# A change to a kernel

A Trainium2 kernel in raw Bass. Each change is traced through the code before it is run; then its result is given, and at the end why.

## The inputs

From the reference program:

~~~python
D_MODEL = 1024
BATCH = 1
SEQ = 256
DEPTH = 1
F32 = jnp.float32
RMS_EPS = 1e-6
N_ATTN_HEADS = 8
ATTN_HEAD_DIM = 64
ATTN_W = N_ATTN_HEADS * ATTN_HEAD_DIM
IDX_HEADS = 16
IDX_DIM = 32
IDX_Q = IDX_HEADS * IDX_DIM
TOPK_MAX = 256
Q_BLOCK = 64
N_BUCKETS = 32
MAX_DISTANCE = 128
RWKV_HEADS = 8
RWKV_HEAD = 64
RWKV_W = RWKV_HEADS * RWKV_HEAD
DECAY_LORA = 64
ICLR_LORA = 64
GATE_LORA = 128
RWKV_IN = 3 * RWKV_W + DECAY_LORA + ICLR_LORA + GATE_LORA
GN_EPS = 64e-5
RWKV_START = 3 * ATTN_W + IDX_Q + IDX_DIM + IDX_HEADS
N_IN = RWKV_START + RWKV_IN + 2 * D_MODEL
IN_SPLITS = (ATTN_W, 2 * ATTN_W, 3 * ATTN_W, 3 * ATTN_W + IDX_Q,
             3 * ATTN_W + IDX_Q + IDX_DIM, RWKV_START,
             RWKV_START + RWKV_IN, RWKV_START + RWKV_IN + D_MODEL)
RWKV_SPLITS = (RWKV_W, 2 * RWKV_W, 3 * RWKV_W, 3 * RWKV_W + DECAY_LORA,
               3 * RWKV_W + DECAY_LORA + ICLR_LORA)
N_EXPERTS = 64
N_GROUPS = 8
TOPK_GROUPS = 4
MOE_TOPK = 8
EXPERT_FF = 256
def setup_inputs(seed=0):
    out = dict(first_inputs(seed))
    for name, value in second_inputs(seed + 1).items():
        if name != "x":
            out[name + "_2"] = value
    return out
def setup_inputs(seed=0):
    import zlib
    import numpy as np
    out = dict(_drawn_inputs(seed))
    spreads = {}
    factors = {'k_k': 5.738,
     'k_a': 5.149,
     'lnx_g': 5.054,
     'lnx_b': 5.701,
     'ev_norm_2': 2.919,
     'diff_lq1_2': 8.0,
     'diff_subln_2': 5.138,
     'mla_g_cq_2': 8.0,
     'mla_g_ckv_2': 8.0,
     'od_norm_2': 6.136,
     'xa_norm_2': 8.0,
     'xa_mem_norm_2': 8.0,
     'final_norm_2': 2.819}
    for name, (base, spread) in spreads.items():
        noise = np.random.default_rng([zlib.crc32(name.encode()), seed]).standard_normal(out[name].shape)
        drawn = base * np.exp(spread * noise) if base else spread * noise
        out[name] = jnp.asarray(drawn.astype(out[name].dtype))
    for name, factor in factors.items():
        out[name] = (out[name] * factor).astype(out[name].dtype)
    return out
~~~

## The kernel

This version passes the check below. Parts that the changes do not touch are left out, as marked.

~~~python
import math
from contextlib import ExitStack
import numpy as np
import concourse.bass as bass
from concourse import mybir
F32 = mybir.dt.float32
FR = mybir.dt.float32r
I32 = mybir.dt.int32
ACT = mybir.ActivationFunctionType
ALU = mybir.AluOpType
AX = mybir.AxisListType
P = 128
S = 256
TT = S // P
D = 1024
DC = D // P
DH = 64
QH = 8
# ... lines 19 to 21 left out
C = 64
NC = S // C
NE = 64
FF = 256
EC = FF // P
CAP = 64
FIXED, WIDE, WHOLE, TWINS, UNITS = 4, 4, 28, 16, 46
NOVF = UNITS // 2
NBLK = FIXED + WIDE + WHOLE + TWINS + NOVF
GRP = 8
LEAD = GRP - FIXED
# ... lines 33 to 35 left out
BIG = 1.0e30
TAKEN = -3.0e38
DECAY = math.exp(-0.5)
# ... lines 39 to 44 stand in the diff
_at = 0
for _name, _rows in COLS:
    COL[_name] = _at
# ... lines 48 to 68 left out
BLOCKS = block_order()
# ... lines 70 to 75 left out
def first_rows():
    rows, n = [], 0
    for kind, i in BLOCKS:
# ... lines 79 to 106 left out
    for n, (kind, i) in enumerate(BLOCKS):
        for half in range(2):
# ... lines 109 to 134 left out
class Stage:
    def __init__(self, nc, name):
        self.nc, self.name = nc, name
        self.ctx = ExitStack()
# ... lines 139 to 148 left out
        for sem in self.sems:
# ... lines 150 to 152 left out
    def sbuf(self, name, shape, dtype=F32):
        return self.ctx.enter_context(self.nc.sbuf_tensor(f"{self.name}_{name}", shape, dtype))
    def sem(self, name):
        sem = self.ctx.enter_context(self.nc.semaphore(f"{self.name}_{name}"))
        self.sems.append(sem)
        return sem
    def block(self):
        return self.nc.Block()
class Chain:
    def __init__(self, eng, sem):
        self.eng, self.sem, self.n = eng, sem, 0
    def step(self, ins):
        self.n += 1
        ins.then_inc(self.sem, 1)
        self.eng.wait_ge(self.sem, self.n)
        return ins
class Weights:
    def __init__(self, nc, ctx):
        self.slots = ctx.enter_context(nc.sbuf_tensor("weight_ring", [P, RING, SLOT], F32))
        self.landed = [ctx.enter_context(nc.semaphore(f"weights_landed_{i}")) for i in range(RING)]
        self.filled = ctx.enter_context(nc.semaphore("banks_filled"))
        self.n_filled = 0
        self.done_at = {}
        self.items = []
        self.index = {}
        self.issued = 0
        self.chosen = self.chosen_ready = None
        self.chosen_seen = False
        self.held = self.expert = None
    def plan(self, stage, key, source, chunks, cols):
        self.index[key] = len(self.items)
        self.items.append((stage, source, chunks, cols))
    def view(self, key):
        n = self.index[key]
        _, _, chunks, cols = self.items[n]
# ... lines 188 to 191 left out
    def load(self, sp, n):
        _, source, chunks, cols = self.items[n]
        if n >= RING:
            sp.wait_ge(self.filled, self.done_at[n - RING])
        dst = self.slots[:, n % RING, 0:chunks * cols].rearrange("p (c n) -> p c n", c=chunks)
# ... lines 197 to 208 left out
class Hybrid:
    def __init__(self, nc, dram, out):
        self.nc, self.dram, self.out = nc, dram, out
        self.ctx = ExitStack()
        self.layer, self.scan, self.mixing, self.shifts = ExitStack(), ExitStack(), ExitStack(), ExitStack()
        self.psum = self.ctx.enter_context(nc.psum_tensor("psum", [P, 8, 512], F32))
        self.w = Weights(nc, self.ctx)
        self.fetched = [self.ctx.enter_context(nc.semaphore(f"rows_{i}_fetched")) for i in range(8)]
# ... lines 217 to 220 left out
    def plan_weights(self):
        d, w = self.dram, self.w
        def wide(stage, name, src, rows_by_chunk, c0, ncols, step=None):
            rows = src.shape[0]
            nk = rows // P
            step = step or SLOT // nk
            how = "(c p) n -> p c n" if rows_by_chunk else "(p c) n -> p c n"
            for i in range(0, ncols, step):
                n = min(step, ncols - i)
                w.plan(stage, (name, i // step), src.rearrange(how, p=P)[:, :, c0 + i:c0 + i + n], nk, n)
        z = d["w_in"][0]
        ada = d["ada_w"][0].rearrange("(p c) n -> p c n", p=P)
# ... lines 233 to 243 stand in the diff
        wide("z", "w_v", z, False, W_V, 512)
        wide("z", "w_iq", z, False, W_IQ, 512)
# ... lines 246 to 251 left out
        wide("moe", "sh_gate", d["sh_gate"][0], False, 0, FF)
        wide("moe", "sh_up", d["sh_up"][0], False, 0, FF)
        wide("moe", "sh_down", d["sh_down"][0], True, 0, D)
        def expert(s, h, name, how, chunks, cols):
            kind, i = BLOCKS[s]
# ... lines 257 to 284 left out
        for i in range(2):
            stage = f"layer{i}"
# ... lines 287 to 294 left out
    def weight_loads(self, block, name):
# ... lines 296 to 299 left out
        done = set(names[:names.index(name) + 1]) if name in names else self.finished
# ... lines 301 to 313 left out
    def products(self, name, units):
# ... lines 315 to 326 left out
        with Stage(nc, name) as st:
            filled, base = w.filled, w.n_filled
            drained = {"act": st.sem("drained_by_act"), "dve": st.sem("drained_by_dve")}
            steps = {"act": st.sem("act_steps"), "dve": st.sem("dve_steps")}
            n = {"act": 0, "dve": 0}
            done = {}
# ... lines 333 to 345 left out
            def halves(t, item):
                _, _, chunks, cols = w.items[w.index[items[item]]]
# ... lines 348 to 364 left out
            with nc.Block() as block:
# ... lines 366 to 388 left out
                def drains(eng, who):
                    chain = Chain(eng, steps[who])
                    upto = splits(eng, who)
                    if first_split < len(items):
                        for i, (a, b) in enumerate(parts):
                            if who == "act":
                                nc.scalar.activation(oh[:, a:b], operand[:, a:b], ACT.Copy).then_inc(op_high, 1)
# ... lines 396 to 400 left out
                    for i, u in enumerate(units):
                        upto(u["item"] + 1)
                        if u["engine"] == who:
                            eng.wait_ge(filled, base + i + 1)
                            if u["order"] > 1:
                                eng.wait_ge(drained[who], u["order"] - 1)
                            u["drain"](eng, self.psum[:, i % BANKS, :], chain).then_inc(drained[who], 1)
# ... lines 408 to 413 left out
    def start(self):
        nc, d, w, ps = self.nc, self.dram, self.w, self.psum
# ... lines 416 to 418 left out
        self.ident = K("identity", [P, P])
# ... lines 420 to 423 left out
        self.rwT = K("rwkv_out", [P, 4, S], self.mixing)
        self.blockones = K("head_block_ones", [P, P], self.mixing)
# ... lines 426 to 430 left out
        self.pair = K("pair_masks", [P, 2, C], self.scan, "right")
        self.restart = K("chunk_restart", [P, S], self.scan, "right")
# ... lines 433 to 438 stand in the diff
            c1, gain = st.sbuf("c_silu", [P, DC]), st.sbuf("gain", [P, DC])
            stat, sq = st.sbuf("stat", [P, 8]), st.sbuf("square", [P, TT, D])
            diag, factor = st.sbuf("diagonal", [P, TT, P]), st.sbuf("factor", [P, S])
            m4, cols = st.sbuf("modulation_rows", [P, 512]), st.sbuf("modulation_columns", [P, 2, DC])
            (c_landed, ident_landed, x_landed, gain_landed, bias_landed, strict_landed, rows_landed) = (st.sem(x) for x in (
                "c_landed", "identity_landed", "x_landed", "gain_landed", "bias_landed", "strict_landed", "rows_landed"))
            (silu, repeated, x_turned, rows_turned, rows_copied, half_sum, summed, rooted, diag_made, spread, m4_made, cols_turned, cols_made,
             steps, normed, act_done) = (st.sem(x) for x in (
# ... lines 447 to 459 left out
            base = w.n_filled
# ... lines 461 to 463 left out
            with nc.Block() as block:
                self.weight_loads(block, "mod1")
                @block.scalar
                def _(act):
                    act.dma_start(c1[:], d["c"][0].rearrange("(p c) -> p c", p=P)).then_inc(c_landed, 16)
                    act.dma_start(self.ident[:], d["c_ident"]).then_inc(ident_landed, 16)
                    for t in range(TT):
                        act.dma_start(self.x[:, t, :], d["x"][0, t * P:(t + 1) * P, :]).then_inc(x_landed, 16)
                    act.dma_start(self.brow[:], d["ada_b"][0].rearrange("(j n) -> j n", n=512)).then_inc(bias_landed, 16)
# ... lines 473 to 477 left out
                    nc.scalar.activation(sq[:, 1, :], self.x[:, 1, :], ACT.Square, accum_out=stat[:, 1:2]).then_inc(half_sum, 1)
# ... lines 479 to 481 left out
                    nc.scalar.activation(stat[:, 2:4], stat[:, 0:2], ACT.Sqrt).then_inc(rooted, 1)
                    for name, n in COLS:
                        src = d[name]
                        src = src[0] if name != "r_k" else src[0].rearrange("h e -> (h e)")
                        act.dma_start(rows[COL[name]:COL[name] + n, :], src.rearrange("(r p) -> r p", p=P)).then_inc(rows_landed, 16)
# ... lines 487 to 490 left out
                    for c in range(4, DC):
                        nc.scalar.activation(self.hT[:, c, :], self.hT[:, c, :], ACT.Identity, bias=cols[:, 0, c:c + 1],
                                             scale=cols[:, 1, c:c + 1]).then_inc(act_done, 1)
                    act.wait_ge(act_done, 4)
                @block.tensor
                def _(pe):
# ... lines 497 to 505 left out
                    for k in range(DC):
                        self.matvec(pe, ("mod1", k), 4, k)
                        if k == 4:
                            pe.wait_ge(diag_made, TT)
                            pe.wait_ge(strict_landed, 16)
# ... lines 511 to 523 stand in the diff
                @block.vector
                def _(dve):
                    v, ch = nc.vector, Chain(dve, steps)
                    dve.wait_ge(ident_landed, 16)
                    v.tensor_copy(self.pick[:], self.ident[0:12, 0:12].unsqueeze(2).to_broadcast([12, 12, 32])).then_inc(repeated, 1)
                    dve.wait_ge(silu, 1)
                    v.tensor_copy(self.c32[:], c1[:].unsqueeze(2).to_broadcast([P, DC, 32])).then_inc(repeated, 1)
# ... lines 531 to 537 left out
                    for t in range(TT):
                        v.tensor_scalar(diag[:, t, :], self.ident[:], stat[:, 2 + t:3 + t], None, ALU.mult).then_inc(diag_made, 1)
                    dve.wait_ge(spread, 1)
                    ch.step(v.tensor_copy(factor[:], ps[:, 5, 0:S]))
                    dve.wait_ge(x_turned, 1)
                    for b in range(4):
                        v.tensor_tensor(self.hT[:, 2 * b:2 * b + 2, :], ps[:, b, :].rearrange("p (c s) -> p c s", c=2),
                                        factor[:].unsqueeze(1).to_broadcast([P, 2, S]), ALU.mult).then_inc(normed, 1)
                    dve.wait_ge(normed, 4)
                    dve.wait_ge(w.filled, base + DC)
# ... lines 548 to 554 stand in the diff
                    for c in range(4):
                        ch.step(v.tensor_scalar(self.hT[:, c, :], self.hT[:, c, :], cols[:, 1, c:c + 1], cols[:, 0, c:c + 1],
                                                ALU.mult, ALU.add))
                    dve.wait_ge(rows_turned, 1)
                    v.tensor_copy(self.col[:], ps[:, 7, 0:NCOL]).then_inc(rows_copied, 1)
                    dve.wait_ge(rows_copied, 1)
    def matvec(self, pe, key, bank, k):
# ... lines 562 to 575 stand in the diff
        return self.col[p0:p1, at:at + 1]
    def count_unit(self, j, layer=0):
        w = self.w
        w.n_filled += 1
        w.done_at[w.index[(("xa_wkv", layer), j)]] = w.n_filled
        return w.n_filled
    def norm(self, name, x, dst, gain_dram, modulate=None, out_dram=None, tokens=None, normed=None, also=None):
        nc = self.nc
        with Stage(nc, name) as st:
            g = st.sbuf("gain", [P, D])
            y = st.sbuf("normed", [P, TT, D]) if normed is None else normed
            done = tokens if tokens is not None else y
            stat = st.sbuf("stat", [P, 8])
            landed, stored = st.sem("gain_landed"), st.sem("stored")
            half_sum, summed, rooted, ready, turned = (st.sem(s) for s in ("half_summed", "summed", "rooted", "ready", "turned"))
            drained, steps = {"act": st.sem("drained_by_act"), "dve": st.sem("drained_by_dve")}, st.sem("dve_steps")
            with nc.Block() as block:
                self.weight_loads(block, name)
                def drain(eng, who, copy):
                    for b in range(0 if who == "dve" else 1, 4, 2):
                        eng.wait_ge(turned, b + 1)
                        copy(dst[:, 2 * b:2 * b + 2, :],
                             self.psum[:, b, :].rearrange("p (c s) -> p c s", c=2)).then_inc(drained[who], 1)
                    eng.wait_ge(drained[who], 2)
                @block.scalar
                def _(act):
                    act.dma_start(g[:], gain_dram.partition_broadcast(P)).then_inc(landed, 16)
# ... lines 603 to 607 left out
                    nc.scalar.activation(stat[:, 2:4], stat[:, 0:2], ACT.Sqrt).then_inc(rooted, 1)
                    if out_dram is not None:
                        for t in range(TT):
                            act.wait_ge(ready, t + 1)
                            act.dma_start(out_dram[:, t, :], y[:, t, :]).then_inc(stored, 16)
# ... lines 613 to 651 left out
    def hold(self, bank, n):
        for _ in range(n):
            self.nc.tensor.matmul(self.psum[:, bank, 0:S], self.ident[:, :], self.strict[:, 0, :], start=True, stop=True)
    def norm_twice(self, loads, early):
        nc, ps, d = self.nc, self.psum, self.dram
        x, dst = self.x, self.hT
        with Stage(nc, "ev_norm") as st:
            g, gc, ge = st.sbuf("gain", [P, D]), st.sbuf("gain_columns", [P, DC]), st.sbuf("even_gain_columns", [P, DC])
            y, sq, stat = st.sbuf("gained", [P, TT, D]), st.sbuf("square", [P, D]), st.sbuf("stat", [P, 16])
# ... lines 661 to 733 left out
    def to_features(self, key, item_chunks, actT, nk, m0, dst, engine, first=True, last=True, func=None, cols=P):
# ... lines 735 to 745 left out
    def to_tokens(self, key, actT, nk, c0, ncols, dst, engine, first=True, last=True):
# ... lines 747 to 771 left out
        for nm, dst in (("w_q", self.qT), ("w_k", self.kT)):
# ... lines 773 to 779 left out
    def rwkv(self):
        nc = self.nc
        with ExitStack() as keep:
            def T(name, shape):
                return keep.enter_context(nc.sbuf_tensor("rw_" + name, shape, F32))
            SC = [P, 4, S]
            gate, bonus, A, R, V, yT = (T(n, SC) for n in ("gate", "bonus", "A", "R", "V", "yT"))
# ... lines 787 to 795 left out
    def rwkv_prepare(self, gate, bonus, A, B, K, R, V, t1, pend):
        nc, col, w, ps = self.nc, self.column, self.w, self.psum
        SC = [P, 4, S]
        N = len(ZR_ORDER)
        with Stage(nc, "rwprep") as st:
# ... lines 801 to 804 left out
            iclr, pp, pprev = bonus, cum, decay
            stay, keep_k = st.sbuf("one_less_mu", [P, 14]), st.sbuf("one_less_k_a", [P, 4])
            (op_high, op_low, high_made, low_made, scaled, shifted, steps, columns_made, inputs_made, lora_filled, norm_filled,
             bonus_filled, decay_made, iclr_made, k_factor_made, squares_made, norms_made, cum_made, before_made, powers_made,
             products_made, rows_copied) = (st.sem(x) for x in (
                 "operand_high_made", "operand_low_made", "weights_high_made", "weights_low_made", "units_scaled", "units_shifted",
                 "dve_steps", "columns_made", "lora_inputs_made", "lora_filled", "norms_filled", "bonus_filled", "decay_made",
# ... lines 812 to 823 stand in the diff
            def halves(buf, t):
                return buf[:, t % 2, :].rearrange("p (c n) -> p c n", c=DC)
            def two(bank):
                return ps[:, bank, :].rearrange("p (c s) -> p c s", c=2)
            def quarter(b0, c):
                return ps[:, b0 + c // 2, (c % 2) * S:(c % 2 + 1) * S]
            with nc.Block() as block:
                self.weight_loads(block, "mod2")
                @block.tensor
                def _(pe):
                    def unit(t):
                        if t >= 3:
                            pe.wait_ge(shifted, t - 2)
                        if t == 0:
                            w.arrived(pe, ("w_zr", ZR_ORDER[0]))
                            wv = w.view(("w_zr", ZR_ORDER[0]))
# ... lines 840 to 856 left out
                        mm.then_inc(lora_filled, 1)
                    def head_sums(b0, sem):
# ... lines 859 to 885 stand in the diff
                    def high(t):
                        w.arrived(act, ("w_zr", ZR_ORDER[t]))
                        if t >= 3:
                            act.wait_ge(w.filled, done[t - 2])
                        a.activation(halves(wh, t), w.view(("w_zr", ZR_ORDER[t])), ACT.Copy).then_inc(high_made, 1)
                    def scale(t):
                        act.wait_ge(w.filled, done[t])
# ... lines 893 to 897 left out
                    for lo, hi in parts:
                        a.activation(oh[:, lo:hi], self.hT[:, lo:hi], ACT.Copy).then_inc(op_high, 1)
# ... lines 900 to 941 left out
                    act.wait_ge(powers_made, 1)
                    a.activation(pp[:], cum[:], ACT.Exp, scale=-DECAY).then_inc(powers_made, 1)
# ... lines 944 to 950 stand in the diff
                def _(dve):
                    v, ch = nc.vector, Chain(dve, steps)
                    def low(t):
                        dve.wait_ge(high_made, t)
                        v.tensor_tensor(halves(wl, t), w.view(("w_zr", ZR_ORDER[t])), halves(wh, t).bitcast(F32),
# ... lines 956 to 1019 left out
    def rwkv_chunks(self, head, B, K, V, BK, pend, gate, bonus, yT):
        nc = self.nc
        W = QH * DH
        with Stage(nc, "rwchunk") as st:
# ... lines 1024 to 1028 left out
            filled, act_done, steps = st.sem("filled"), st.sem("act_done"), st.sem("dve_steps")
# ... lines 1030 to 1098 left out
            with ExitStack() as scope, nc.Block() as block:
# ... lines 1100 to 1102 left out
                def product(b, a, x, sem):
                    for h in range(QH):
                        for lo in (0, C):
                            rows = slice(lo, lo + C)
# ... lines 1107 to 1109 left out
                def _(pe):
                    for q in range(2):
                        pe.wait_ge(xt_made, q + 1)
                        for h in range(QH):
                            for lo in (0, C):
                                rows = slice(lo, lo + C)
# ... lines 1116 to 1133 left out
                def _(act):
                    for q in range(2):
                        act.wait_ge(x_turned, q + 1)
                        nc.scalar.activation(X[:, q, :], ps[:, 6 + q, :], ACT.Copy).then_inc(x_made, 1)
                    for k in range(K_ALL):
# ... lines 1139 to 1141 left out
                        nc.scalar.activation(t1[k % 2], ps[:, k % 2, :], ACT.Copy).then_inc(t1_done, 1)
                @block.vector
                def _(dve):
# ... lines 1145 to 1148 left out
                    for q in range(2):
                        ch.step(v.tensor_tensor(by_head(XT[:, q, :]), by_head(LT[:, q, :]), mask(0), ALU.mult))
                        v.tensor_tensor(by_head(XT[:, q, :]), by_head(XT[:, q, :]),
                                        eye[:].unsqueeze(1).to_broadcast([P, QH, C]), ALU.add).then_inc(xt_made, 1)
# ... lines 1153 to 1169 left out
                        v.tensor_tensor(XT[:, q, :], XT[:, q, :], ps[:, 4 + q, :], ALU.add).then_inc(xtdone, 1)
                    dve.wait_ge(xtdone, K_ALL)
            with Stage(nc, "rwseq") as s2:
# ... lines 1173 to 1178 stand in the diff
                    def _(pe):
                        low = lambda n: C * (n % 2)
                        def of(t, i, n):
                            return t[low(n):low(n) + C, i, n // 2, :]
                        def out(n, kind, h):
                            lo, at, i = low(n), h % 2 * DH, h // 2 * DH
                            if kind == 0:
# ... lines 1186 to 1192 left out
                        def free(n, kind):
# ... lines 1194 to 1197 left out
                            for i in range(QH):
                                h = i if kind else i % 4 * 2 + i // 4
                                a, x = ((H(of(pairs, 0, n), place(h)), value(n, h)), None,
                                        (H(of(tok, 1, n), h), value(n, h)), (value(n, h), H(of(pairs, 2, n), place(h))))[kind]
                                mm = nc.tensor.matmul(out(n, kind, h), a, x, start=(h < 2), stop=False, skip_group_check=True)
                            mm.then_inc(free_parts, 1)
                        for kind in (0, 2, 3):
                            free(0, kind)
# ... lines 1206 to 1212 stand in the diff
                                mm = nc.tensor.matmul(out(n, 0, h), head(0, h, t0, t1_), S_(h), start=False, stop=True, skip_group_check=True)
                            mm.then_inc(pe_done, 1)
                            for h in range(QH):
# ... lines 1216 to 1222 stand in the diff
                                                      H(rhs[lo:lo + C, :], i), start=True, stop=True)
                            mm.then_inc(pe_done, 1)
# ... lines 1225 to 1227 left out
                            for h in range(QH):
                                mm = nc.tensor.matmul(out(n, 2, h), H(of(tok, 0, n), h), H(sa[lo:lo + C, :], place(h)), start=False,
                                                      stop=True, skip_group_check=True)
# ... lines 1231 to 1238 left out
                    def _(dve):
                        v = nc.vector
                        v.memset(state[:], 0.0).then_inc(dve_d, 1)
                        for n in range(NC):
# ... lines 1243 to 1251 left out
                            v.tensor_tensor(sv, sv, pend[:, :, n:n + 1].to_broadcast([P, 4, DH]), ALU.mult).then_inc(dve_d, 1)
                        dve.wait_ge(dve_d, 4 * NC + 1)
                    @block.scalar
                    def _(act):
                        for n in range(NC):
                            act.wait_ge(pe_done, 4 * n + 4)
                            nc.scalar.activation(yT[:, :, n * C:(n + 1) * C], by_head(ps[:, 6 + n % 2, 0:256]),
                                                 ACT.Copy).then_inc(act_d, 1)
                        act.wait_ge(act_d, NC)
        self.scan.close()
# ... lines 1262 to 1342 stand in the diff
        with Stage(nc, name) as st:
            logit = st.sbuf("logits", [P, 2, ns * TT, S])
# ... lines 1345 to 1347 left out
            scored, maxed, exped, normed, turned, copied, valued, stored = (st.sem(x) for x in (
                "scored", "maxed", "exped", "normed", "turned", "copied", "valued", "stored"))
            steps = st.sem("dve_steps")
            with nc.Block() as block:
                self.weight_loads(block, name)
                @block.tensor
                def _(pe):
                    for i in range(-1, n + 2):
# ... lines 1356 to 1363 left out
                        if 1 <= i <= n:
# ... lines 1365 to 1367 left out
                            else:
                                if i >= 4:
                                    pe.wait_ge(stored, i - 3)
# ... lines 1371 to 1443 left out
    def sparse_attention(self):
        nc, ps = self.nc, self.psum
        L = lambda n, s: self.keep(n, s, self.mixing)
        self.attnT = L("attn_out", [P, 4, S])
        rows = nc.dram_tensor("bias_rows", [QH, 2 * S], F32).ap()
        with Stage(nc, "dsa_keep") as keep:
            bias = keep.sbuf("bias", [P, QH, TT, S])
            with Stage(nc, "dsa") as st:
# ... lines 1452 to 1455 left out
                brow = st.sbuf("bias_row", [QH, 2 * S])
                vals, vout, stored, landed = st.sem("bias_values"), st.sem("bias_out"), st.sem("stored"), st.sem("landed")
                dots, drained, steps = st.sem("dots"), st.sem("drained"), st.sem("steps")
                w, gates = self.w, [("w_ga", i, self.ga) for i in range(4)] + [("w_gr", i, self.gr) for i in range(4)]
                base = w.n_filled
# ... lines 1461 to 1464 left out
                with nc.Block() as block:
                    self.weight_loads(block, "dsa")
                    @block.tensor
                    def _(pe):
# ... lines 1469 to 1481 left out
                        for g, (name, i, _) in enumerate(gates):
                            pe.wait_ge(drained, 8 + g + 1)
                            w.arrived(pe, (name, i))
                            wv = w.view((name, i))
# ... lines 1486 to 1491 left out
                    def _(act):
                        act.wait_ge(vout, 1)
                        act.dma_start(rows, brow[:]).then_inc(stored, 16)
                        act.wait_ge(stored, 16)
                        for h in range(QH):
                            src = bass.AP(tensor=rows.tensor, offset=h * 2 * S, ap=[[1, P], [P, TT], [1, S]])
                            act.dma_start(shifted[:, h], src).then_inc(landed, 16)
                        act.wait_ge(landed, 16 * QH)
                        for g, (_, i, dst) in enumerate(gates):
                            act.wait_ge(w.filled, base + g + 1)
                            nc.scalar.activation(dst[:, 2 * i:2 * i + 2, :], ps[:, g, :].rearrange("p (c s) -> p c s", c=2),
                                                 ACT.Sigmoid).then_inc(gated, 1)
                        act.wait_ge(gated, len(gates))
# ... lines 1505 to 1510 stand in the diff
                        for t in range(TT):
                            for b in range(8):
# ... lines 1513 to 1515 left out
                                w = self.iw[:, t, h0:h0 + 5:4].unsqueeze(2).to_broadcast([P, 2, S])
# ... lines 1517 to 1566 left out
    def residual(self, name, key, srcT, nk, c0, gate=None):
# ... lines 1568 to 1584 left out
    def moe(self):
        nc, ps, w, d = self.nc, self.psum, self.w, self.dram
# ... lines 1587 to 1590 left out
        with Stage(nc, "moe") as st:
# ... lines 1592 to 1605 left out
            NGRP, COLS = group(NBLK - 1) + 1, 2 * NBLK
            pos, posT = st.sbuf("place", [P, TT, NE]), st.sbuf("place_T", [NE, S])
            tab = [table[:, j * COLS:(j + 1) * COLS] for j in range(3)] + [table[:, 3 * COLS:]]
            order, cols, over = st.sbuf("order_key", [NE, NE]), st.sbuf("expert_columns", [NE, 12]), st.sbuf("over", [NE, NE])
# ... lines 1610 to 1614 left out
            chosen = st.sbuf("chosen_experts", [1, 2 * COLS], I32)
# ... lines 1616 to 1627 left out
            rows = nc.dram_tensor("expert_rows", [NBLK * CAP, D], F32).ap()
# ... lines 1629 to 1643 left out
            stored = [st.sem(f"block_out_{i}_stored") for i in range(3)]
            fetched = self.fetched
            w.chosen, w.chosen_ready = chosen, chosen_made
            base = w.n_filled
# ... lines 1648 to 1658 left out
            for s in range(NBLK):
                kind, last = BLOCKS[s][0], s + 1 if BLOCKS[s][0] == "wide" else s
# ... lines 1661 to 1682 left out
            def weights_of(name, s, h):
                kind = BLOCKS[s][0]
# ... lines 1685 to 1704 left out
            with nc.Block() as block:
                self.weight_loads(block, "moe")
                @block.tensor
                def _(pe):
                    for j, name in enumerate(("sh_gate", "sh_up")):
                        w.arrived(pe, (name, 0))
                        wv = w.view((name, 0))
# ... lines 1712 to 1727 left out
                    wv = w.view(("sh_down", 0))
# ... lines 1729 to 2125 left out
    def memory_unit(self, pe, j, bank, layer=0):
        nc, w, ps = self.nc, self.w, self.psum
        key = (("xa_wkv", layer), j)
        w.arrived(pe, key)
        wv = w.view(key)
# ... lines 2131 to 2139 left out
        dst = self.mkT[:, 2 * j:2 * j + 2, :] if j < 4 else self.mv[:, :, (j - 4) * 256:(j - 3) * 256]
# ... lines 2141 to 2152 left out
    def unit(self, key, groups, dst, src_view, engine, first=True, last=True, scale=None, func=None):
# ... lines 2154 to 2162 left out
        lo, hi = slice(0, 32), slice(32, 64)
# ... lines 2164 to 2179 left out
        nc, ps, d = self.nc, self.psum, self.dram
# ... lines 2181 to 2386 left out
        nc, ps = self.nc, self.psum
# ... lines 2388 to 2501 left out
        nc, ps, w, d = self.nc, self.psum, self.w, self.dram
        last, NG, scale = i == 1, 16, 256 ** -0.5
# ... lines 2504 to 2509 left out
        base = w.n_filled
        for t, key in enumerate(keys):
            w.done_at[w.index[key]] = base + t + 1
        w.n_filled = base + len(keys)
# ... lines 2514 to 2522 left out
        N = S + TT
        two = lambda bank: bank.rearrange("p (c s) -> p c s", c=2)
# ... lines 2525 to 3010 left out
~~~

## The check

Each version is built for the chip and then run in the instruction-level simulator with its race detector on. The run must end, and the outputs must be finite and agree with the reference within bounds. A version can fail by a data race, a semaphore race, a deadlock, NaN or inf, wrong values, a read of memory that it has not written, or a refusal by the build. The simulator fills memory that was never written with NaN and refuses most reads of bytes that still belong to an earlier tile. The race detector takes semaphore waits and drains, with what follows from them, as order. Queue order serves between TensorE's matmuls and transposes, except in the row-tile case below; on another engine it does not order a compute instruction's write after an earlier compute instruction's read, whatever the distance. It also counts as data races, when nothing orders them, two engines on one PSUM bank and 32-partition quadrant, reads included; two matmuls from different row tiles of one tiling mode into one bank and quadrant; and two Pool instructions in which different Q7 cores both read or both write the same 16 partitions, the cores being counted from each operand's start partition. A wait on an engine's compute instruction covers its earlier compute instructions. Most reads of SBUF or PSUM bytes last written under another tensor's name are refused, padding included.

## Change 1, to the kernel above

~~~diff
--- before.py
+++ after.py
@@ -39,6 +39,8 @@
 W_Q, W_K, W_V, W_IQ, W_IK, W_IW = 0, 512, 1024, 1536, 2048, 2080
 W_ZR, W_GA, W_GR = 2096, 3888, 4912
 ZR_ORDER = (6, 2, 3, 0, 1, 4, 5)
+PREP_ORDER = (("zr", 0), ("zr", 1), ("mod", 0), ("zr", 2), ("mod", 1), ("zr", 3), ("mod", 2), ("mod", 3), ("zr", 4),
+              ("mod", 4), ("zr", 5), ("mod", 5), ("mod", 6), ("zr", 6), ("mod", 7))
 COLS = (("tshift_mu", 14), ("decay_w0", 4), ("iclr_a0", 4), ("k_k", 4), ("k_a", 4), ("r_k", 4),
         ("lnx_g", 4), ("lnx_b", 4), ("diff_subln_2", 1), ("mla_g_cq_2", 2), ("mla_g_ckv_2", 1))
 COL = {}
@@ -233,11 +235,17 @@
         for k in range(DC):
             w.plan("mod1", ("mod1", k), ada[:, k:k + 1, 0:2 * D], 1, 2 * D)
         zr = z.rearrange("(p c) n -> p c n", p=P)
-        for i in ZR_ORDER:
-            w.plan("zr", ("w_zr", i), zr[:, :, W_ZR + i * FF:W_ZR + (i + 1) * FF], DC, FF)
-        for k in range(2 * DC):
+        def modulation(stage, k):
             c0 = 2 * D * (1 + k // DC)
-            w.plan("mod2" if k < DC else "rwnorm", ("mod2", k), ada[:, k % DC:k % DC + 1, c0:c0 + 2 * D], 1, 2 * D)
+            w.plan(stage, ("mod2", k), ada[:, k % DC:k % DC + 1, c0:c0 + 2 * D], 1, 2 * D)
+        for kind, n in PREP_ORDER:
+            if kind == "zr":
+                c0 = W_ZR + ZR_ORDER[n] * FF
+                w.plan("mod2", ("w_zr", ZR_ORDER[n]), zr[:, :, c0:c0 + FF], DC, FF)
+            else:
+                modulation("mod2", n)
+        for k in range(DC, 2 * DC):
+            modulation("rwseq", k)
         wide("z", "w_ikw", z, False, W_IK, 48)
         wide("z", "w_q", z, False, W_Q, 512)
         wide("z", "w_k", z, False, W_K, 512)
@@ -433,6 +441,7 @@
         self.c32 = K("c_repeated", [P, DC, 32], self.mixing)
         self.brow = K("modulation_bias", [12, 512], self.mixing)
         self.pick = K("bias_choice", [12, 12, 32], self.mixing)
+        self.mod_landed = self.ctx.enter_context(nc.semaphore("modulation_landed"))
         self.later_landed = self.ctx.enter_context(nc.semaphore("later_constants_landed"))
         with Stage(nc, "start") as st:
             rows = st.sbuf("param_rows", [NCOL, P])
@@ -511,13 +520,10 @@
                             nc.tensor.matmul(ps[:, 5, 0:S], ones, diag[:].rearrange("p t q -> p (t q)"), start=True,
                                              stop=True).then_inc(spread, 1)
                     pe.wait_ge(m4_made, 1)
-                    for v in range(2):
+                    for c in range(DC):
                         for half in range(2):
-                            j = 2 * v + half
-                            for c in range(DC):
-                                mm = nc.tensor.matmul(ps[half * DH:(half + 1) * DH, 6, v * DC + c:v * DC + c + 1],
-                                                      m4[:, bass.DynSlice(c, DH, DC)], self.ident[:, 32 * j:32 * j + 1],
-                                                      start=True, stop=True)
+                            mm = nc.tensor.matmul(ps[half * DH:(half + 1) * DH, 6, 4 * c:4 * c + 4],
+                                                  m4[:, bass.DynSlice(c, DH, DC)], self.ident[:, 0:P:32], start=True, stop=True)
                     mm.then_inc(cols_turned, 1)
                     pe.wait_ge(rows_landed, 16 * len(COLS))
                     nc.tensor.transpose(ps[:, 7, 0:NCOL], rows[:, :], self.ident[0:NCOL, 0:NCOL]).then_inc(rows_turned, 1)
@@ -548,7 +554,10 @@
                     v.tensor_copy(m4[:], ps[:, 4, :]).then_inc(m4_made, 1)
                     dve.wait_ge(gain_landed, 16)
                     dve.wait_ge(cols_turned, 1)
-                    ch.step(v.tensor_copy(cols[:].rearrange("p v c -> p (v c)"), ps[:, 6, 0:2 * DC]))
+                    for half in range(2):
+                        lo = half * DH
+                        ch.step(v.tensor_copy(cols[lo:lo + DH].rearrange("p v c -> p c v"),
+                                              ps[lo:lo + DH, 6, 0:4 * DC].rearrange("p (c v h) -> p c v h", c=DC, h=2)[:, :, :, half]))
                     v.scalar_tensor_tensor(out=cols[:, 1, :], in0=cols[:, 1, :], scalar=1.0, in1=gain[:], op0=ALU.add,
                                            op1=ALU.mult).then_inc(cols_made, 1)
                     dve.wait_ge(cols_made, 1)
@@ -562,14 +571,14 @@
         nc, w = self.nc, self.w
         w.arrived(pe, key)
         wv = w.view(key)
-        for j in range(4):
-            mm = nc.tensor.matmul(self.psum[32 * j:32 * j + 32, bank, :], self.c32[:, k, :], wv[:, 0, j * 512:(j + 1) * 512],
-                                  start=(k == 0), stop=False, skip_group_check=True)
-        if k == DC - 1:
+        if k % DC == 0:
             part = 0 if key[0] == "mod1" else 1 + key[1] // DC
             for j in range(4):
-                mm = nc.tensor.matmul(self.psum[32 * j:32 * j + 32, bank, :], self.pick[:, 4 * part + j, :], self.brow[:, :],
-                                      start=False, stop=True, skip_group_check=True)
+                nc.tensor.matmul(self.psum[32 * j:32 * j + 32, bank, :], self.pick[:, 4 * part + j, :], self.brow[:, :],
+                                 start=True, stop=False, skip_group_check=True)
+        for j in range(4):
+            mm = nc.tensor.matmul(self.psum[32 * j:32 * j + 32, bank, :], self.c32[:, k % DC, :], wv[:, 0, j * 512:(j + 1) * 512],
+                                  start=False, stop=(k % DC == DC - 1), skip_group_check=True)
         mm.then_inc(w.filled, 1)
     def column(self, name, i=0, p0=0, p1=P):
         at = COL[name] + i
@@ -812,12 +821,10 @@
                  "iclr_made", "k_factor_made", "squares_made", "norms_made", "cum_made", "before_made", "powers_made",
                  "bonus_products_made", "modulation_rows_copied"))
             base = w.n_filled
-            done = [base + t + 1 for t in range(N)]
-            for t, i in enumerate(ZR_ORDER):
-                w.done_at[w.index[("w_zr", i)]] = done[t]
-            for k in range(DC):
-                w.done_at[w.index[("mod2", k)]] = base + N + k + 1
-            w.n_filled = base + N + DC
+            done = [base + PREP_ORDER.index(("zr", t)) + 1 for t in range(N)]
+            for n, (kind, i) in enumerate(PREP_ORDER):
+                w.done_at[w.index[("w_zr", ZR_ORDER[i]) if kind == "zr" else ("mod2", i)]] = base + n + 1
+            w.n_filled = base + len(PREP_ORDER)
             dst = {6: small[:, 0:2, :], 2: kr[:, 0:2, :], 3: kr[:, 2:4, :], 0: R[:, 0:2, :], 1: R[:, 2:4, :],
                    4: V[:, 0:2, :], 5: V[:, 2:4, :]}
             parts = [(0, DC // 2), (DC // 2, DC)]
@@ -859,27 +866,34 @@
                         for c in range(4):
                             mm = nc.tensor.matmul(quarter(b0, c), self.blockones[:, :], t1[:, c, :], start=True, stop=True)
                         mm.then_inc(sem, 1)
+                    def modulation(*ks):
+                        for k in ks:
+                            self.matvec(pe, ("mod2", k), 7, k)
                     unit(0)
                     unit(1)
                     pe.wait_ge(self.later_landed, 16 * self.n_later)
                     pe.wait_ge(inputs_made, 2)
                     lora(0, DH, 0, 0, 3)
+                    modulation(0)
                     unit(2)
                     lora(DH, P, 512, 0, 5)
+                    modulation(1)
                     pe.wait_ge(decay_made, 1)
                     lora(0, P, 1024, 1, 3)
                     unit(3)
+                    modulation(2, 3)
                     pe.wait_ge(iclr_made, 1)
                     pe.wait_ge(squares_made, 1)
                     head_sums(5, norm_filled)
                     unit(4)
+                    modulation(4)
                     unit(5)
+                    modulation(5, 6)
                     unit(6)
+                    modulation(7)
                     pe.wait_ge(products_made, 1)
                     pe.wait_ge(k_factor_made, 2)
                     head_sums(3, bonus_filled)
-                    for k in range(DC):
-                        self.matvec(pe, ("mod2", k), 7, k)
                 @block.scalar
                 def _(act):
                     a = nc.scalar
@@ -944,7 +958,7 @@
                     a.activation(pprev[:], decay[:], ACT.Exp, scale=-DECAY).then_inc(powers_made, 1)
                     scale(5)
                     scale(6)
-                    act.wait_ge(w.filled, base + N + DC)
+                    act.wait_ge(w.filled, base + len(PREP_ORDER))
                     a.activation(self.mod_rows[:, 0, :], ps[:, 7, :], ACT.Copy).then_inc(rows_copied, 1)
                     act.wait_ge(rows_copied, 1)
                 @block.vector
@@ -1173,6 +1187,10 @@
                 state, rhs, sa = s2.sbuf("state", [P, 4 * DH]), s2.sbuf("rhs", [P, W]), s2.sbuf("sa", [P, W])
                 pe_done, dve_d, act_d = s2.sem("pe_done"), s2.sem("dve_done"), s2.sem("act_done")
                 free_parts, state_part = s2.sem("free_parts"), s2.sem("state_part")
+                w, base = self.w, self.w.n_filled
+                for k in range(DC):
+                    w.done_at[w.index[("mod2", DC + k)]] = base + k + 1
+                w.n_filled = base + DC
                 with nc.Block() as block:
                     self.weight_loads(block, "rwseq")
                     @block.tensor
@@ -1206,7 +1224,7 @@
                         for n in range(NC):
                             t0, t1_ = n * C, (n + 1) * C
                             lo = low(n)
-                            self.hold(3, 1)
+                            self.matvec(pe, ("mod2", DC + 2 * n), 3, DC + 2 * n)
                             pe.wait_ge(dve_d, 4 * n + 1)
                             pe.wait_ge(free_parts, 3 * n + 3)
                             for h in range(QH):
@@ -1216,7 +1234,7 @@
                                 mm = nc.tensor.matmul(out(n, 3, h), S_(h), head(3, h, t0, t1_), start=False, stop=False,
                                                       skip_group_check=True)
                             mm.then_inc(state_part, 1)
-                            self.hold(3, 1)
+                            self.matvec(pe, ("mod2", DC + 2 * n + 1), 3, DC + 2 * n + 1)
                             pe.wait_ge(dve_d, 4 * n + 2)
                             for i in range(QH):
                                 mm = nc.tensor.matmul(H(ps[lo:lo + C, 2, :], i), H(XT[lo:lo + C, n // 2, :], i),
@@ -1262,81 +1280,86 @@
         self.g2 = self.keep("gate_2", [P, D], self.layer, "right")
         self.mod = self.keep("modulation_2", [P, 3 * D], self.shifts, "right")
         with Stage(nc, "rwgn") as s2:
-            mean, sq = s2.sbuf("mean", [P, 4, S]), s2.sbuf("sq", [P, 4, S])
-            choose = s2.sbuf("row_choice", [P, 4, P])
-            chosen, widened, kept = s2.sem("choice_made"), s2.sem("rows_widened"), s2.sem("rows_kept")
+            sq, rest = s2.sbuf("sq", [P, 4, S]), s2.sbuf("rest", [P, 4, S])
+            warm = s2.sbuf("warm", [P, 1])
+            root, spread = s2.sbuf("root", [P, S]), s2.sbuf("head_choice", [P, 2, DH])
+            rows = nc.dram_tensor("modulation_rows", [2, 4, 512], F32).ap()
+            (mean_filled, var_filled, spread_filled, squared, chosen, var_made, rooted, inverted, steps, stored) = (
+                s2.sem(x) for x in ("means_filled", "variances_filled", "inverse_spread", "squared", "choice_made", "variance_made",
+                                    "rooted", "inverted", "dve_steps", "rows_stored"))
             ps, w = self.psum, self.w
-            row_copied, base = s2.sem("second_row_copied"), w.n_filled
-            for k in range(DC):
-                w.done_at[w.index[("mod2", DC + k)]] = base + k + 1
-            w.n_filled = base + DC
+            row_copied = s2.sem("second_row_copied")
+            def two(bank):
+                return ps[:, bank, :].rearrange("p (c s) -> p c s", c=2)
             with nc.Block() as block:
                 self.weight_loads(block, "rwnorm")
-                pe2, dve2, act2, st2 = s2.sem("pe2"), s2.sem("dve2"), s2.sem("act2"), s2.sem("steps2")
                 @block.tensor
                 def _(pe):
                     for c in range(4):
                         mm = nc.tensor.matmul(ps[:, c // 2, (c % 2) * S:(c % 2 + 1) * S], self.blockones[:, :], yT[:, c, :],
                                               start=True, stop=True)
-                    mm.then_inc(pe2, 1)
-                    def widen(i):
-                        if i >= 4:
-                            pe.wait_ge(kept, i - 3)
-                        nc.tensor.matmul(ps[:, 4 + i % 4, :], choose[:, i % 4, :], self.mod_rows[:, i // 4, :], start=True,
-                                         stop=True).then_inc(widened, 1)
-                    pe.wait_ge(chosen, 1)
-                    for i in range(4):
-                        widen(i)
-                    pe.wait_ge(dve2, 1)
+                    mm.then_inc(mean_filled, 1)
+                    self.hold(5, 4)
+                    pe.wait_ge(squared, 1)
                     for c in range(4):
-                        mm = nc.tensor.matmul(ps[:, 2 + c // 2, (c % 2) * S:(c % 2 + 1) * S], self.blockones[:, :], sq[:, c, :],
+                        mm = nc.tensor.matmul(ps[32 * c:32 * c + 32, 2, 0:S], self.blockones[:, 0:P:4], sq[:, c, :],
                                               start=True, stop=True)
-                    mm.then_inc(pe2, 1)
-                    for k in range(DC):
-                        self.matvec(pe, ("mod2", DC + k), 0, k)
-                    pe.wait_ge(row_copied, 1)
-                    for i in range(4, 8):
-                        widen(i)
+                    mm.then_inc(var_filled, 1)
+                    self.hold(5, 12)
+                    pe.wait_ge(chosen, 4)
+                    pe.wait_ge(inverted, 1)
+                    for c in range(4):
+                        lo = 32 * c
+                        mm = nc.tensor.matmul(ps[:, c // 2, (c % 2) * S:(c % 2 + 1) * S],
+                                              spread[lo:lo + 32].rearrange("p u m -> p (u m)"), root[lo:lo + 32, :],
+                                              start=True, stop=True)
+                    mm.then_inc(spread_filled, 1)
                 @block.vector
                 def _(dve):
-                    v, ch = nc.vector, Chain(dve, st2)
-                    dve.wait_ge(pe2, 1)
+                    v, ch = nc.vector, Chain(dve, steps)
+                    dve.wait_ge(mean_filled, 1)
                     for b in range(2):
-                        ch.step(v.scalar_tensor_tensor(out=yT[:, 2 * b:2 * b + 2, :].rearrange("p c s -> p (c s)"),
-                                                       in0=ps[:, b, :], scalar=-1.0 / DH,
-                                                       in1=yT[:, 2 * b:2 * b + 2, :].rearrange("p c s -> p (c s)"),
-                                                       op0=ALU.mult, op1=ALU.add))
-                    v.tensor_tensor(sq[:], yT[:], yT[:], ALU.mult).then_inc(dve2, 1)
-                    dve.wait_ge(pe2, 2)
-                    for b in range(2):
-                        last = v.tensor_scalar(mean[:, 2 * b:2 * b + 2, :].rearrange("p c s -> p (c s)"), ps[:, 2 + b, :],
-                                               1.0 / DH, 64e-5, ALU.mult, ALU.add)
-                        ch.step(last) if b == 0 else last.then_inc(dve2, 1)
-                    dve.wait_ge(act2, 1)
-                    ch.step(v.reciprocal(mean[:], mean[:]))
-                    ch.step(v.tensor_tensor(yT[:], yT[:], mean[:], ALU.mult))
+                        last = v.scalar_tensor_tensor(out=yT[:, 2 * b:2 * b + 2, :], in0=two(b), scalar=-1.0 / DH,
+                                                      in1=yT[:, 2 * b:2 * b + 2, :], op0=ALU.mult, op1=ALU.add)
+                    ch.step(last)
+                    v.tensor_tensor(sq[:], yT[:], yT[:], ALU.mult).then_inc(squared, 1)
+                    dve.wait_ge(squared, 1)
+                    ch.step(v.tensor_tensor(yT[:], yT[:], gate[:], ALU.mult))
+                    dve.wait_ge(var_filled, 1)
+                    v.tensor_scalar(root[:], ps[:, 2, 0:S], 1.0 / DH, 64e-5, ALU.mult, ALU.add).then_inc(var_made, 1)
+                    for c in range(2):
+                        v.scalar_tensor_tensor(out=rest[:, c, :], in0=bonus[:, c, :], scalar=self.column("lnx_b", c), in1=gate[:, c, :],
+                                               op0=ALU.add, op1=ALU.mult).then_inc(steps, 1)
+                    dve.wait_ge(rooted, 1)
+                    v.reciprocal(root[:], root[:]).then_inc(inverted, 1)
+                    for c in range(2, 4):
+                        v.scalar_tensor_tensor(out=rest[:, c, :], in0=bonus[:, c, :], scalar=self.column("lnx_b", c), in1=gate[:, c, :],
+                                               op0=ALU.add, op1=ALU.mult).then_inc(steps, 1)
+                    dve.wait_ge(spread_filled, 1)
                     for c in range(4):
-                        ch.step(v.tensor_scalar(yT[:, c, :], yT[:, c, :], self.column("lnx_g", c), self.column("lnx_b", c),
-                                                ALU.mult, ALU.add))
-                    ch.step(v.tensor_tensor(yT[:], yT[:], bonus[:], ALU.add))
-                    ch.step(v.tensor_tensor(self.rwT[:], yT[:], gate[:], ALU.mult))
+                        v.scalar_tensor_tensor(out=yT[:, c, :], in0=yT[:, c, :], scalar=self.column("lnx_g", c),
+                                               in1=ps[:, c // 2, (c % 2) * S:(c % 2 + 1) * S], op0=ALU.mult,
+                                               op1=ALU.mult).then_inc(steps, 1)
+                    dve.wait_ge(steps, ch.n + 8)
+                    v.tensor_tensor(self.rwT[:], yT[:], rest[:], ALU.add).then_inc(steps, 1)
+                    dve.wait_ge(steps, ch.n + 9)
                 @block.scalar
                 def _(act):
-                    nc.scalar.activation(choose[:], self.ident[:, 0:P:32].unsqueeze(2).to_broadcast([P, 4, P]),
-                                         ACT.Copy).then_inc(chosen, 1)
-                    def keep_row(i):
-                        act.wait_ge(widened, i + 1)
-                        dst = self.mod[:, i * 512:(i + 1) * 512] if i < 6 else self.g2[:, (i - 6) * 512:(i - 5) * 512]
-                        nc.scalar.activation(dst, ps[:, 4 + i % 4, :], ACT.Copy).then_inc(kept, 1)
-                    for i in range(4):
-                        keep_row(i)
-                    act.wait_ge(dve2, 2)
-                    nc.scalar.activation(mean[:], mean[:], ACT.Sqrt).then_inc(act2, 1)
-                    act.wait_ge(w.filled, base + DC)
-                    nc.scalar.activation(self.mod_rows[:, 1, :], ps[:, 0, :], ACT.Copy).then_inc(row_copied, 1)
-                    for i in range(4, 8):
-                        keep_row(i)
-                    act.wait_ge(kept, 8)
+                    act.dma_start(rows[0], self.mod_rows[0:P:32, 0, :]).then_inc(stored, 16)
+                    nc.scalar.activation(warm[:], self.ident[:, 0:1], ACT.Sqrt)
+                    for c in range(4):
+                        lo = 32 * c
+                        nc.scalar.activation(spread[lo:lo + 32], self.ident[lo:lo + 32, lo:lo + 32:16].unsqueeze(2).to_broadcast([32, 2, DH]),
+                                             ACT.Copy).then_inc(chosen, 1)
+                    act.wait_ge(var_made, 1)
+                    nc.scalar.activation(root[:], root[:], ACT.Sqrt).then_inc(rooted, 1)
+                    nc.scalar.activation(self.mod_rows[:, 1, :], ps[:, 3, :], ACT.Copy).then_inc(row_copied, 1)
+                    act.wait_ge(row_copied, 1)
+                    act.dma_start(rows[1], self.mod_rows[0:P:32, 1, :]).then_inc(stored, 16)
+                    act.wait_ge(stored, 32)
+                    flat = rows.rearrange("a j n -> (a j n)")
+                    act.dma_start(self.mod[:], flat[0:3 * D].partition_broadcast(P)).then_inc(self.mod_landed, 16)
+                    act.dma_start(self.g2[:], flat[3 * D:4 * D].partition_broadcast(P)).then_inc(self.mod_landed, 16)
     def attend(self, name, units, scale, ns=1, neg_lam=None):
         nc, ps = self.nc, self.psum
         n = len(units)
@@ -1505,6 +1528,7 @@
                     @block.vector
                     def _(dve):
                         v, ch = nc.vector, Chain(dve, steps)
+                        dve.wait_ge(self.mod_landed, 32)
                         dve.wait_ge(vals, 1)
                         v.tensor_copy(brow[:], ps[0:QH, 0, :]).then_inc(vout, 1)
                         ch.step(v.tensor_scalar(msk[:], self.causal[:], -1.0, BIG, ALU.add, ALU.mult))
~~~

### Trace

1. The hunks, in order.
- `PREP_ORDER`: 7 "zr" and 8 "mod" entries.
- `plan_weights`: ring items follow `PREP_ORDER`; ("mod2", 8..15) are planned for stage "rwseq".
- `start`: new semaphore `mod_landed`.
- `start`, TensorE: 16 matmuls into bank 6, columns `4c:4c+4`, moving operand `ident[:, 0:P:32]`.
- `start`, VectorE: `cols` is filled in two partition halves from bank 6.
- `matvec`: the bias matmul comes first with `start=True`; the index is `k % DC`.
- `rwkv_prepare`: `done`, `done_at`, `n_filled`, the interleaved `modulation` into bank 7, the final ScalarE count.
- "rwseq": `done_at` for mod2 8..15; `hold(3, 1)` becomes `matvec` into bank 3.
- "rwgn": rewritten over banks 0, 1, 2, 3 and 5, with `root`, `spread`, `rest`, `warm` and DRAM `rows`.
- "dsa": VectorE holds for `mod_landed` 32.

2. `cols` in `start`. The old code put `m4[32j, c + 8m]` at partition `half*64 + m`, column `8v + c`, with `j = 2v + half`. The new matmul puts the same value, for all four j, at column `4c + j`. The view `(c v h)` gives column `4c + 2v + h`, and `[..., half]` on partitions `lo:lo + DH` selects `j = 2v + half`. For c=3, v=1, half=1 the column is 15, so j=3, as before. The read follows `cols_turned`. All sixteen matmuls are single ones with `start=True`, so cleared bits harm nothing.

3. `matvec` accumulation. At `k % DC == 0` each j clears and writes its own quadrant of the bank with `start=True`; eight products then add. `part` is 0, 1 and 2 for mod1, mod2 0 and mod2 8. Is the 12-row bias matmul a different row tile from the products? Both take operands from partition 0, so the row position is the same. The bias now reads `pick` and `brow` at k=0 instead of k=7. The TensorE waits on `repeated` and `bias_landed` would stand in lines 497 to 505, which are left out.

4. Counts in `rwkv_prepare`. TensorE issues unit 0, unit 1, mod 0, unit 2, mod 1, unit 3, mod 2, mod 3, unit 4, mod 4, unit 5, mod 5, mod 6, unit 6, mod 7. This is `PREP_ORDER` exactly, so `done` is base + 1, 2, 4, 6, 9, 11, 14 and the last count is base + 15, which `act.wait_ge(w.filled, base + len(PREP_ORDER))` matches. `high(t)` uses `done[t - 2]` and `scale(t)` uses `done[t]`, both of which follow the new numbers. Bank 7 stays open across the units: `lora` and `head_sums` start at banks 3 and 5, and the units' bank is in the left-out lines 840 to 856.

5. "rwseq". Trips n=0..3 run k = 8, 9 up to 14, 15 and raise `filled` to base + 8, equal to `done_at`. Bank 3 was the `hold` bank, and both `hold(3, 1)` calls in the diff are replaced. One printed neighbour writes bank 2, and ScalarE reads banks 6 and 7. Whether lines 1225 to 1238 hold another write to bank 3 is left out.

6. "rwgn", variance. `blockones[:, 0:P:4]` has 32 columns: m < 16 is the first head, m ≥ 16 the second. The output for chunk c goes to `ps[32c:32c+32, 2, 0:S]`, four column tiles with a full 128-row contraction. It follows `squared`, and VectorE reads it after `var_filled`. `root` passes through `var_made`, `rooted` and `inverted` in turn. `spread[lo + r, u, m]` is `ident[lo + r, lo + 16u]`, so output partition `64u + m` takes `root[lo + 16u]`, the right head. The result `yT*gate*g*inv + (bonus + b)*gate` equals the old formula.

7. VectorE counts. `ch.step` runs twice, so `ch.n` is 2. Then 2 + 2 + 4 increments bring `steps` to 10 = `ch.n + 8`, and the last add gives 11. `yT` is overwritten by the gate product only after `dve.wait_ge(squared, 1)`. The spread matmuls overwrite banks 0 and 1 after `inverted`, which VectorE raises after its first `ch.step` completed the reads of the means. These orders hold.

8. The spread matmuls. Their operands are `spread[lo:lo + 32]` and `root[lo:lo + 32, :]`, a contraction of 32 rows starting at `lo = 32 * c`. The Trainium skill, "TensorE: Matmul & The Clock Gate", states that the row of the tile position comes from the partition where the operands start, and that matmuls in distinct row groups run concurrently. The stationary operand has 2 × 64 = 128 columns, so each output covers all four quadrants.
- c=0: row tile 0, bank 0, columns 0:256.
- c=1: row tile 32, bank 0, columns 256:512.
- c=2: row tile 64, bank 1, columns 0:256.
- c=3: row tile 96, bank 1, columns 256:512.

Does anything separate c=0 from c=1? The loop holds no semaphore: `pe.wait_ge(chosen, 4)` and `pe.wait_ge(inverted, 1)` stand before it, and the only increment is `mm.then_inc(spread_filled, 1)` after it. All four share one tiling, 32 rows by 128 columns. The Trainium skill, "PSUM — Partial Sum Buffer", states that two writes from different row tiles of one tiling mode into one bank and quadrant collide, and that software must synchronise them. Disjoint columns do not help, and queue order does not count across row tiles. The pairs (0, 1) in bank 0 and (2, 3) in bank 1 are unordered on every schedule.

9. Are the operands legal? Start partitions 0, 32, 64 and 96 are the positions the tensor engine allows for a tile, and the outputs start at partition 0 or at `32c`. The ScalarE copies into `spread` read and write the same 32 partitions. No printed line breaks a build rule. SBUF growth is small: `rest` replaces `mean`, and `root` and `spread` add 1.5 KiB against 2 KiB for `choose`.

10. ScalarE in "rwgn". The copy of `ps[:, 3, :]` has no `w.filled` line of its own. It follows `var_made`, which follows `var_filled` on a later TensorE instruction, and that covers the earlier matvecs. `hold` now writes bank 5, apart from that read. The DRAM reads follow `stored` 32, the total of both stores. `flat[0:3 * D]` is six rows of 512 and `flat[3 * D:4 * D]` the last two, matching the old `i < 6` split. The removed `kept` 8 is replaced by `mod_landed` 32 on VectorE in "dsa"; the readers of `mod` and `g2` are left out. `warm` has one writer and no reader.

11. Weighing. Counts, indices and values agree in steps 2 to 7 and 10. The earlier open points rest on left-out lines and show no fault in print. The fault of step 8 is certain and is met in "rwgn" at the second spread matmul, into bank 0. The forecast is a data race reported as a PSUM bank conflict across row tiles.

Verdict before the run: it fails with a data race (chance of passing: 8 in 100).

### Result

The version failed with a data race.

~~~text
PsumBankConflict: PSUM bank conflict (core 0): PE WRITE(psum) and the earlier PE WRITE(psum) both use PSUM bank 0, partitions 0-31, and nothing orders them: the earlier instruction is PE instruction #1379 and engine PE is only synchronized with PE instructions through #1366. PSUM collision: two Tensor Engine matmuls from different row tiles (stationary operands at SBUF partitions 0 and 32, tiling mode 32x128) write the same PSUM bank quadrant (partitions 0-127 and 0-127) without ordering. The PE array runs different row tiles of one tiling mode concurrently; on trn2 this is NRT error 1004 (PSUM_COLLISION) at 4 or more fp32 columns per matmul and silently wrong sums at 1-2 columns.
Prior Instruction I-2239 :  PE Matmult wait:S[rwgn_inverted]>=1 out=[dt.float32@psum_set:[[4096, 128], [1, 256]]] in=[dt.float32@rwgn_root_set:[[256, 32], [1, 256]], dt.float32@rwgn_head_choice_set:[[128, 32], [1, 128]]] start_tensor_calc=True stop_tensor_calc=True tile_size=(32, 128) tile_position=(0, 0) 
Current Instruction I-2240 :  PE Matmult out=[dt.float32@psum_set+256:[[4096, 128], [1, 256]]] in=[dt.float32@rwgn_root_set+8192:[[256, 32], [1, 256]], dt.float32@rwgn_head_choice_set+4096:[[128, 32], [1, 128]]] start_tensor_calc=True stop_tensor_calc=True tile_size=(32, 128) tile_position=(32, 0) 
~~~

## Trying a fix

Step 8 found this: I-2239 and I-2240 are the spread matmuls c=0 and c=1, at tile positions (0, 0) and (32, 0), both in bank 0; c=2 and c=3 repeat it in bank 1. The repair gives each row tile its own bank and moves VectorE's read along.

~~~diff
--- before.py
+++ after.py
@@ -1311,5 +1311,5 @@
                     for c in range(4):
                         lo = 32 * c
-                        mm = nc.tensor.matmul(ps[:, c // 2, (c % 2) * S:(c % 2 + 1) * S],
+                        mm = nc.tensor.matmul(ps[:, c % 2 + 6 * (c // 2), 0:S],
                                               spread[lo:lo + 32].rearrange("p u m -> p (u m)"), root[lo:lo + 32, :],
                                               start=True, stop=True)
@@ -1339,5 +1339,5 @@
                     for c in range(4):
                         v.scalar_tensor_tensor(out=yT[:, c, :], in0=yT[:, c, :], scalar=self.column("lnx_g", c),
-                                               in1=ps[:, c // 2, (c % 2) * S:(c % 2 + 1) * S], op0=ALU.mult,
+                                               in1=ps[:, c % 2 + 6 * (c // 2), 0:S], op0=ALU.mult,
                                                op1=ALU.mult).then_inc(steps, 1)
                     dve.wait_ge(steps, ch.n + 8)
~~~

The four row tiles now write banks 0, 1, 6 and 7, so no two share a bank and quadrant. Banks 0 and 1 were read before `inverted`; the old "rwgn" also wrote 6 and 7 without a wait on "rwseq". No count or allocation changes. VectorE reads the same values at the new places. The remaining risk is a later fault hidden so far, perhaps among left-out readers of `mod` and `g2`; passing is likelier. Chance of passing: 83 in 100.

The patched version passed the check.

The run confirms that banks 0, 1, 6 and 7 keep the four row tiles apart and that VectorE reads the right values there; the patched version was not run on a chip. The patch cures the fault: it moves the outputs and adds no wait. It keeps every part of the change and uses two more banks. The hidden fault that the forecast feared did not appear in this check.

## Why change 1 failed

The deciding rule is in the Trainium skill, "PSUM — Partial Sum Buffer": row tiles of one tiling mode may not write one bank and quadrant unordered. At 256 columns a chip would raise error 1004 (not run). Before the change, every printed matmul of "rwgn" took operands that start at partition 0: `self.blockones[:, :]`, `choose[:, i % 4, :]` and, in `matvec`, `self.c32[:, k, :]` over all 128 partitions, and the bias matmul in `matvec` over the 12 of `pick` and `brow`. No two stood at different row positions, so queue order sufficed.

The trace in hindsight. Step 8 decided it and holds: it took the row tile from the operands' start partition and found no wait inside the loop. Both pairs it named are separated in the patched version. Steps 3, 4, 5 and 10 rested on left-out lines: the waits for `pick` and `brow`, the units' bank, other writes to bank 3, and the readers of `mod` and `g2`. The patched version alters only the spread banks and VectorE's read of them, so those doubts are closed for this check.

To carry over. Where a change slices matmul operands at different start partitions (`lo = 32 * c`), list each matmul's row tile beside its PSUM bank and quadrants. Two row tiles of one tiling mode need separate banks, separate quadrants of a bank, or a semaphore wait or an explicit drain between them; disjoint columns and queue order do not separate them.
